# A change to a kernel

A Trainium2 kernel in raw Bass. Each change is traced through the code before it is run; then its result is given, and at the end why.

## The inputs

From the reference program:

~~~python
D_MODEL = 1024
BATCH = 1
SEQ = 256
DEPTH = 2
N_MIXERS = 2
N_HGRN_LAYERS = (DEPTH + 1) // 2
N_DSA_LAYERS = DEPTH // 2
HGRN_EXPAND = 128
HGRN_HEADS = D_MODEL // HGRN_EXPAND
HGRN_DK = HGRN_EXPAND
HGRN_DV = D_MODEL // HGRN_HEADS
HGRN_CHUNK = 32
ATT_HEADS = 16
ATT_HEAD_DIM = D_MODEL // ATT_HEADS
ATT_KV_HEADS = 2
ATT_GROUP = ATT_HEADS // ATT_KV_HEADS
IDX_HEADS = 8
IDX_HEAD_DIM = 64
TOPK_MAX = 256
Q_BLOCK = 128
DSA_SPLITS = (ATT_HEADS * ATT_HEAD_DIM, ATT_KV_HEADS * ATT_HEAD_DIM, ATT_KV_HEADS * ATT_HEAD_DIM,
              IDX_HEADS * IDX_HEAD_DIM, IDX_HEAD_DIM, IDX_HEADS)
DSA_IN_WIDTH = sum(DSA_SPLITS)
REL_BUCKETS = 32
REL_MAX_DIST = 128
D_FF = 2816
CONV_WIDTH = 3
EPS = 1e-6
NEG_BIG = -1e30
TINY = 1e-30
N_A_LAYERS = DEPTH // 2
N_B_LAYERS = DEPTH - N_A_LAYERS
CHUNK = 128
GMLP_HALF = 2 * D_MODEL
GMLP_GROUPS = 16
GMLP_GROUP_DIM = GMLP_HALF // GMLP_GROUPS
N_HEADS = 8
QK_NOPE = 128
QK_ROPE = 64
V_DIM = 128
KV_RANK = 256
Q_RANK = 512
def setup_inputs(seed=0):
    out = dict(first_inputs(seed))
    for name, value in second_inputs(seed + 1).items():
        if name != "x":
            out[name + "_2"] = value
    return out
def setup_inputs(seed=0):
    import zlib
    import numpy as np
    out = dict(_drawn_inputs(seed))
    spreads = {}
    factors = {'ffn_conv_b': 2.789,
     'ffn_post_g_2': 3.678,
     'mix_pre_g_2': 2.957,
     'gmlp_ln_g_2': 6.76,
     'gmlp_ln_b_2': 6.932,
     'gmlp_b_s_2': 4.459,
     'kv_norm_g_2': 4.174,
     'kv_a_norm_g_2': 4.549,
     'mla_q_norm_g_2': 8.0}
    for name, (base, spread) in spreads.items():
        noise = np.random.default_rng([zlib.crc32(name.encode()), seed]).standard_normal(out[name].shape)
        drawn = base * np.exp(spread * noise) if base else spread * noise
        out[name] = __import__('jax').numpy.asarray(drawn.astype(out[name].dtype))
    for name, factor in factors.items():
        out[name] = (out[name] * factor).astype(out[name].dtype)
    return out
~~~

## The kernel

This version passes the check below. Parts that the changes do not touch are left out, as marked.

~~~python
from contextlib import ExitStack
import numpy as np
import concourse.bass as bass
from concourse import mybir
ALU = mybir.AluOpType
ACT = mybir.ActivationFunctionType
F32 = mybir.dt.float32
F32R = mybir.dt.float32r
I32 = mybir.dt.int32
AX_X = mybir.AxisListType.X
P = 128
L = 256
TB = L // P
D = 1024
KT = D // P
# ... lines 16 to 30 left out
G2 = 16
# ... lines 32 to 76 left out
def two_blocks_kernel(nc, T, out):
# ... lines 78 to 85 left out
    def feat(w, a, n=P):
        return [(lambda s: s.rearrange("p (k m) -> p k m", k=KT)[:, :, 0:n], w[:, :, a:a + n])]
    def twice(w, a):
        return two(w, a, a)
    def two(w, a, b):
        v = lambda s, o: s.rearrange("p (k m) -> p k m", k=KT)[:, :, o:o + 64]
# ... lines 92 to 113 left out
    phase("gmlp", [rows(T["gmlp_w_in_2"][0], k, 2048 + hf * D) for hf in range(2) for k in range(8)]
# ... lines 115 to 137 left out
    with ExitStack() as ctx:
# ... lines 139 to 145 left out
        x_hi = sb("x_hi", [P, KT, L], F32R)
        x_lo = sb("x_lo", [P, KT, L], F32R)
        h_hi = sb("h_hi", [P, 2, L], F32R)
        h_lo = sb("h_lo", [P, 2, L], F32R)
# ... lines 150 to 153 left out
        SQ = sb("SQ", [P, KT, L])
# ... lines 155 to 157 left out
        us = sb("us", [P, L])
        ua = sb("ua", [P, L])
        hid = sb("hid", [P, 2, L])
# ... lines 161 to 183 left out
        ps = ctx.enter_context(nc.psum_tensor("ps", [P, 8, 512], F32))
# ... lines 185 to 216 left out
        mask_r = h_hi[:, :, :].rearrange("p a l -> p (a l)")[:, 0:ATT_W]
        ident_r = h_lo[:, 0, 0:P]
# ... lines 219 to 223 left out
        U, V2 = cut(0, G2, L), cut(4 * K1, 2, 2048)
        WS, WST = cut(8 * K1, G2, P), cut(10 * K1, G2, P)
        lng, lnb = cut(12 * K1, 2048), cut(14 * K1, 2048)
        bsB = cut(8 * K1, G2, P)
        lnsum, lnst = cut(16 * K1, 2, 4), cut(16 * K1 + 16, 2, 8)
# ... lines 229 to 237 left out
        near_mask = lambda n: col(cst, CC["level"] + n * BLK, BLK).unsqueeze(1).broadcast_to([P, TB * HG, BLK])
# ... lines 239 to 247 left out
        lo_done = sem("lo_done")
        used = sem("used")
# ... lines 250 to 253 left out
        def S(name):
            if name not in sems:
                sems[name] = sem(name)
            return sems[name]
# ... lines 258 to 290 left out
        def load(sp, c, srcs, n=0, c0=None):
            c0 = c if c0 is None else c0
            s = c0 % RING
            if c0 >= RING:
                sp.wait_ge(lo_done, c - RING + 1)
# ... lines 296 to 299 left out
        def split_hi(act, c0, n=0):
# ... lines 301 to 306 left out
            nc.scalar.activation(w_hi[:, s, :], raw[:, s, :], ACT.Copy).then_inc(hi_done, 1)
        def split_lo(dve, c0, n=0):
# ... lines 309 to 312 left out
            nc.vector.tensor_tensor(w_lo[:, s, :], raw[:, s, :], w_hi[:, s, :].bitcast(F32), ALU.subtract)\
                .then_inc(lo_done, 1)
# ... lines 315 to 320 left out
        def feat_tile(pe, o, c0, m0=0, K=KT, n=0, x_wait=None, xk=0):
            s = c0 % RING
            whi, wlo = wv(s, K)
            for k in range(K):
                if x_wait is not None:
                    pe.wait_ge(*x_tiles("x_lo_done", x_wait, k + 1))
                last = mm3(pe, o, whi[:, k, m0:m0 + P], wlo[:, k, m0:m0 + P], x_hi[:, xk + k, :], x_lo[:, xk + k, :],
# ... lines 328 to 330 left out
        def tok_rows(pe, banks, c0, k, K):
            s = c0 % RING
            for tb in range(TB):
                for hf in range(2):
# ... lines 335 to 337 left out
                    last = mm3(pe, o, x_hi[:, k, t], x_lo[:, k, t], w_hi[:, s, f], w_lo[:, s, f], k == 0, k == K - 1)
            return last
        ENDS = ["hgrn", "ffn0", "dsa", "ffn1", "ffn2", "gmlp", "ffn3", "ffn4", "mla", "ffn5"]
        ORDER = {n: BY_HALF if n in ("hgrn", "ffn0") else BY_ROWS for n in ENDS}
        def out_rows(pe, c0, hi, lo, first, last, name, part=(0, 1, 2, 3)):
            s = c0 % RING
            for i in part:
                tb, hf = ORDER[name][i]
                t = slice(tb * P, tb * P + P)
                f = slice(hf * 512, hf * 512 + 512)
                mm = mm3(pe, ps[:, 4 + 2 * tb + hf, :], hi[:, t], lo[:, t], w_hi[:, s, f], w_lo[:, s, f], first, last)
                if last and i < 3:
                    mm.then_inc(S("acc_bank"), 1)
            return mm
# ... lines 352 to 356 left out
        def pe_turn(pe, n):
            early = n in NORMED
            if early:
                pe.wait_ge(*rows_of(n, 2))
                for k in range(KT):
# ... lines 362 to 373 left out
        def act_turned(act, n, gain, free):
            if free:
                act.wait_ge(used, free)
            for q in range(4):
                act.wait_ge(*once("turned", n, 4, q + 1))
                for k in (2 * q, 2 * q + 1):
                    nc.scalar.activation(x_hi[:, k, :], turn_bank(n, q)[:, (k % 2) * L:(k % 2) * L + L], ACT.Copy,
# ... lines 381 to 396 left out
        def dve_turned(dve, n, gain):
            for q in range(4):
                dve.wait_ge(*x_tiles("x_hi_done", n, 2 * q + 2))
                for k in (2 * q, 2 * q + 1):
                    nc.vector.scalar_tensor_tensor(x_lo[:, k, :], turn_bank(n, q)[:, (k % 2) * L:(k % 2) * L + L], vcol(*gain(k)),
                                                   x_hi[:, k, :].bitcast(F32), ALU.mult, ALU.subtract).then_inc(S("x_lo_done"), 1)
# ... lines 403 to 436 left out
        def dve_post(dve, n, name, factor=1.0):
            p = POST.index(n)
            g = gain_rows[n]
            for tb in range(TB):
                for hf in range(2):
# ... lines 442 to 445 left out
                    if not hf:
                        nc.vector.tensor_scalar(f_b[:, tb:tb + 1], f_sq[:, tb, 0:1], 1.0 / (D * factor ** 2), 1e-6 / factor ** 2,
                                                ALU.mult, ALU.add).then_inc(S("f_b"), 1)
# ... lines 449 to 453 left out
                for hf in range(2):
                    f = slice(hf * 512, hf * 512 + 512)
                    nc.vector.scalar_tensor_tensor(H[:, tb, f], sq_flat[:, tb * D + hf * 512:tb * D + hf * 512 + 512],
                                                   f_r[:, tb:tb + 1], H[:, tb, f], ALU.mult, ALU.add).then_inc(S("h_rows"), 1)
# ... lines 458 to 460 left out
        def ffn_sp(sp, f):
            c0 = start[FN[f]]
            def g(i, c, cc):
                load(sp, c, [(lambda s: s.rearrange("p (k m) -> p k m", k=KT), gate_src[f][:, :, bass.ds(i * P, P)])], c0=cc)
            def u(i, c, cc):
                load(sp, c, [(lambda s: s.rearrange("p (k m) -> p k m", k=KT), up_src[f][:, :, bass.ds(i * P, P)])], c0=cc)
# ... lines 467 to 482 left out
        def ffn_pe(pe, f):
# ... lines 484 to 486 left out
            gate_read, up_read = ("gate_read", "up_read") if conv else ("plain_gs", "hid")
            def up_part(i, n, i0):
                par = i0 % 2
                c = tile_chunk(c0, i0)
                for what, read in enumerate((gate_read, up_read)):
                    pe.wait_ge(lo_done, c + what + 1 + RING * n)
# ... lines 493 to 502 left out
            def down_part(i, n, i0, c, part=(0, 1, 2, 3)):
                if 0 in part:
                    pe.wait_ge(lo_done, c + 1 + RING * n)
                    pe.wait_ge(*tile("hid_lo", f, i + 1))
                par = i0 % 2
                mm = out_rows(pe, c, h_hi[:, par, :], h_lo[:, par, :], i0 == 0, i0 == NF - 1, n_, part)
                if 3 in part:
# ... lines 510 to 539 left out
        def ffn_act(act, f):
# ... lines 541 to 543 left out
            def high(i, par):
                act.wait_ge(*tile("hid", f, i + 1))
                nc.scalar.activation(h_hi[:, par, :], hid[:, par, :], ACT.Copy).then_inc(S("hid_hi"), 1)
            def it(i, n, i0):
# ... lines 548 to 550 left out
                if conv:
# ... lines 552 to 556 left out
                    if i0 > 0:
                        high(i - 1, 1 - par)
# ... lines 559 to 562 left out
                if conv:
                    act.wait_ge(*tile("up_read", f, i + 1))
                    nc.scalar.activation(ua[:, :], us[:, :], ACT.Identity, scale=conv_col(2, f, NF + i),
                                         bias=conv_col("b", f, NF + i)).then_inc(S("up_tap"), 1)
                elif i0 > 0:
                    high(i - 1, 1 - par)
# ... lines 569 to 582 left out
            if f == 4:
                for j in range(2):
                    act.wait_ge(S("kc_n"), j + 1)
                    nc.scalar.activation(kc_hi[:, j, :], cA[:, j, :], ACT.Copy, scale=vcol("kv_a_norm_g_2", j)).then_inc(S("kc_hi"), 1)
            root_table(act)
            act.wait_ge(used, c0 + 64)
            high(21, 1)
            for c in (64, 65):
                split_hi(act, c0 + c + HI_AHEAD)
        def low(dve, f, i, par):
            dve.wait_ge(*tile("hid_hi", f, i))
            nc.vector.tensor_tensor(h_lo[:, par, :], hid[:, par, :], h_hi[:, par, :].bitcast(F32), ALU.subtract)\
                .then_inc(S("hid_lo"), 1)
        def conv_dve(dve, f):
# ... lines 597 to 602 left out
            def tap(src, dst, t, tile):
                return nc.vector.scalar_tensor_tensor(dst[:, t:L], src[:, 0:L - t], conv_col(2 - t, f, tile), dst[:, t:L],
                                                      ALU.mult, ALU.add)
            def up_first(i):
                dve.wait_ge(*tile("up_tap", f, i))
                own(-1, i, tap(us[:, :], ua, 1, NF + i - 1))
            def up_second(i):
                own(-1, i)
                own(0, i, tap(us[:, :], ua, 2, NF + i - 1))
            def product(i, par):
                own(0, i)
                dve.wait_ge(*tile("silu", f, i))
                nc.vector.tensor_tensor(hid[:, par, :], sl[:, par, :], ua[:, :], ALU.mult).then_inc(S("hid"), 1)
            def it(i, n, i0):
# ... lines 617 to 636 left out
                nc.vector.tensor_tensor(us[:, :], ps[:, 2 * par + 1, 0:L], R[:, :], ALU.mult).then_inc(S("up_read"), 1)
# ... lines 638 to 648 left out
        def plain_dve(dve, f):
            c0 = start[FN[f]]
            def it(i, n, i0):
# ... lines 652 to 666 left out
                nc.vector.tensor_tensor(hid[:, par, :], ps[:, 2 * par + 1, 0:L], ga[:, :], ALU.mult).then_inc(S("hid"), 1)
            for i in range(3):
                it(i, 0, i)
            if f == 4:
                dve.wait_ge(S("sum_done"), 1)
                nc.vector.tensor_scalar(RT[:, :], ps[:, 7, 0:L], 1.0 / 256, 1e-6, ALU.mult, ALU.add).then_inc(S("kc_v"), 1)
# ... lines 673 to 680 left out
            if f == 4:
                for j in range(2):
                    dve.wait_ge(S("kc_hi"), j + 1)
                    nc.vector.scalar_tensor_tensor(kc_lo[:, j, :], cA[:, j, :], vcol("kv_a_norm_g_2", j),
                                                   kc_hi[:, j, :].bitcast(F32), ALU.mult, ALU.subtract).then_inc(S("kc_lo"), 1)
# ... lines 686 to 695 left out
        lbt = sb("lbt", [P, 4, KT])
# ... lines 697 to 706 left out
        def hgrn_pe(pe):
# ... lines 708 to 719 left out
            for t in range(16):
                pe.wait_ge(lo_done, c0 + t + 1)
# ... lines 722 to 734 left out
            def score(n, g):
# ... lines 736 to 748 left out
                for hd in range(4 * g, 4 * g + 4):
# ... lines 750 to 752 left out
                    for tb in range(TB):
# ... lines 754 to 759 left out
                        elif n == 6:
# ... lines 761 to 770 left out
            def value_rows(k):
                c = c0 + 16 + k
                pe.wait_ge(lo_done, c + 1)
# ... lines 774 to 776 left out
                tok_rows(pe, (4, 5, 6, 7), c, k, KT).then_inc(used, 1)
            def gate_tile(t):
                c = c0 + 24 + t
                pe.wait_ge(lo_done, c + 1)
# ... lines 781 to 807 left out
            def project(j):
                pe.wait_ge(S("hg_oxlo"), j // 2 + 1)
                pe.wait_ge(lo_done, c0 + 33 + j)
                out_rows(pe, c0 + 32 + j, x_hi[:, j, :], x_lo[:, j, :], j == 0, j == KT - 1, "hgrn").then_inc(used, 1)
# ... lines 812 to 831 left out
        def hgrn_act(act):
# ... lines 833 to 835 left out
            nc.scalar.activation(vec[:, 0:16], ps[:, 0, 0:16], ACT.Copy).then_inc(S("gain0"), 1)
# ... lines 837 to 852 left out
            def bounded(g):
# ... lines 854 to 858 left out
                for j in range(4 * g, 4 * g + 4):
                    nc.scalar.activation(kk[:, j, :], kk[:, j, :], ACT.Copy, scale=lbt[:, 3, j:j + 1]).then_inc(S("hg_k"), 1)
            for t in range(16):
                split_hi(act, c0 + t + HI_AHEAD)
                if t == 1:
                    act.wait_ge(S("vec_ps"), 2)
                    nc.scalar.activation(vec[:, 16:VSTAGES * P], ps[:, 5, 16:VSTAGES * P], ACT.Copy).then_inc(S("vec_own"), 1)
# ... lines 866 to 875 left out
            for n in range(8):
                split_hi(act, c0 + 16 + n + HI_AHEAD)
                if n == 6:
                    act.wait_ge(S("pd_zero"), 1)
                    act.wait_ge(S("hg_pred"), 6)
                    for j in range(4):
                        t = slice(BLK * j, BLK * j + BLK)
                        nc.scalar.activation(Pd[t, :, :, t].rearrange("p a b c -> p (a b) c"), Pn[t, :, :], ACT.Copy)\
                            .then_inc(S("hg_pd"), 1)
                if n == 7:
                    act.wait_ge(S("hg_sc"), 14)
                    for m in range(2):
                        nc.scalar.activation(Pd[64 * m:64 * m + 32, :, :, 64 * m + 32:64 * m + 64].rearrange("p a b c -> p (a b) c"),
                                             ps[64 * m:64 * m + 32, 2, :].rearrange("p (a c) -> p a c", c=32), ACT.Copy)\
                            .then_inc(S("hg_pd"), 1)
            act.wait_ge(S("hg_sc"), 16)
            for tb in range(TB):
                nc.scalar.activation(Pd[0:64, tb, :, 64:P], ps[0:64, (3, 0)[tb], :].rearrange("p (a c) -> p a c", c=64), ACT.Copy)\
# ... lines 894 to 897 left out
            for b in range(4):
                nc.scalar.activation(Vh[:, b // 2, (b % 2) * 512:(b % 2) * 512 + 512], ps[:, 4 + b, :], ACT.Copy,
                                     scale=r_tok[:, b // 2:b // 2 + 1]).then_inc(S("hg_v"), 1)
            for hg in range(2):
                act.wait_ge(S("hg_sc"), 17 + hg)
                nc.scalar.activation(flat(P01[:, 4 * hg:4 * hg + 4, :]), ps[:, 1 + hg, :], ACT.Copy).then_inc(S("hg_pd"), 1)
# ... lines 904 to 919 left out
            def highs(g):
                act.wait_ge(S("hg_out"), g + 1)
                nc.scalar.activation(x_hi[:, 2 * g:2 * g + 2, :], og[:, 2 * g:2 * g + 2, :], ACT.Copy).then_inc(S("hg_oxhi"), 1)
# ... lines 923 to 936 left out
            for j in range(1, 8):
                split_hi(act, c0 + 32 + j + HI_AHEAD)
                if j == 2:
                    for n in range(2):
                        act.wait_ge(S("ang"), n + 1)
                        nc.scalar.activation((sinT, cosT)[n][:, :], (us, ua)[n][:, :], ACT.Sin).then_inc(S("trig"), 1)
# ... lines 943 to 948 left out
        def rope_angles(dve):
# ... lines 950 to 953 left out
            for n, (dst, shift) in enumerate(((us, 0.0), (ua, HALF_PI))):
                linked(dve, nc.vector.tensor_scalar(gs[:, 1, :], gs[:, 0, :], float(1 / (2 * np.pi)), shift / (2 * np.pi),
                                                    ALU.mult, ALU.add))
                linked(dve, nc.vector.tensor_scalar(gs[:, 1, :], gs[:, 1, :], ROUND, None, ALU.add))
                linked(dve, nc.vector.tensor_scalar(gs[:, 1, :], gs[:, 1, :], ROUND, None, ALU.subtract))
                linked(dve, nc.vector.scalar_tensor_tensor(dst[:, :], gs[:, 1, :], -TWO_PI_A, gs[:, 0, :], ALU.mult, ALU.add))
                linked(dve, nc.vector.scalar_tensor_tensor(dst[:, :], gs[:, 1, :], -TWO_PI_B, dst[:, :], ALU.mult, ALU.add))
                linked(dve, nc.vector.scalar_tensor_tensor(dst[:, :], gs[:, 1, :], -TWO_PI_C, dst[:, :], ALU.mult, ALU.add))
                linked(dve, nc.vector.tensor_scalar(dst[:, :], dst[:, :], shift, 3.1415925, ALU.add, ALU.min))
                nc.vector.tensor_scalar(dst[:, :], dst[:, :], -3.1415925, None, ALU.max).then_inc(S("ang"), 1)
        def hgrn_dve(dve):
# ... lines 965 to 983 left out
            def widen(n, g):
# ... lines 985 to 988 left out
                dd = lambda i: d[:, :, i:i + 1].broadcast_to([P, 4 * L // (2 * h), h])
# ... lines 990 to 1001 left out
            for t in range(16):
                split_lo(dve, c0 + t + AHEAD)
                if t == 2:
                    dve.wait_ge(S("vec_own"), 1)
                    lb0 = VROW["hgrn_lower_bounds"]
                    nc.vector.tensor_tensor(lbt[:, 0, :], vec[:, lb0:lb0 + KT], vec[:, lb0:lb0 + KT], ALU.subtract)\
# ... lines 1008 to 1011 left out
                if t == 3:
# ... lines 1013 to 1015 left out
                    linked(dve, nc.vector.tensor_tensor(lbt[:, 2, :], lbt[:, 1, :], lbt[:, 1, :], ALU.subtract))
                    nc.vector.tensor_scalar(lbt[:, 3, :], lbt[:, 2, :], -1.0, 1.0, ALU.mult, ALU.add).then_inc(S("lb_done"), 1)
# ... lines 1018 to 1033 left out
            def normalise(hg):
# ... lines 1035 to 1037 left out
                for tb in range(TB):
                    nc.vector.tensor_tensor(on[hg][:, tb, :].rearrange("p (h v) -> p h v", h=4),
                                            ps[:, 4 + 2 * hg + tb, :].rearrange("p (h v) -> p h v", h=4),
                                            oss[:, 2 * hg + tb, :].unsqueeze(2).broadcast_to([P, 4, P]), ALU.mult)\
                        .then_inc(S("hg_onorm"), 1)
            def gated(g):
                two = slice(2 * g, 2 * g + 2)
                dve.wait_ge(S("hg_silu"), g // 2 + 1)
                dve.wait_ge(S("hg_turn"), g + 1)
                nc.vector.scalar_tensor_tensor(flat(og[:, two, :]), ps[:, 1 + g % 2, :], vcol("hgrn_gate_norm", 0),
                                               flat(Gh[:, two, :]), ALU.mult, ALU.mult).then_inc(S("hg_out"), 1)
            def lows(g):
                two = slice(2 * g, 2 * g + 2)
                dve.wait_ge(S("hg_oxhi"), g + 1)
                nc.vector.tensor_tensor(x_lo[:, two, :], og[:, two, :], x_hi[:, two, :].bitcast(F32), ALU.subtract)\
                    .then_inc(S("hg_oxlo"), 1)
            for t in range(8):
# ... lines 1055 to 1059 left out
                if t == 5:
                    normalise(1)
                    gated(0)
                    gated(1)
# ... lines 1064 to 1066 left out
            gated(2)
            gated(3)
# ... lines 1069 to 1075 left out
        def dve_residual(dve, name, h_sem):
            for i, (tb, hf) in enumerate(ORDER[name]):
                acc_complete(dve, name, i)
                f = slice(hf * 512, hf * 512 + 512)
                nc.vector.tensor_tensor(H[:, tb, f], H[:, tb, f], ps[:, 4 + 2 * tb + hf, :], ALU.add).then_inc(h_sem, 1)
        DSA_COUNT = {"lps": 8, "lsb": 16, "mn": 16, "exp": 32, "tps": 16, "pt": 16, "ops": 8, "xhi": 8, "xlo": 8}
        def att_pe(pe, n, NH, per, c_out, logits, value, between):
            def out_part(t, part=(0, 1, 2, 3)):
                return out_rows(pe, c_out + t, x_hi[:, t, :], x_lo[:, t, :], t == 0, t == KT - 1, "mla", part)
            for h in range(-1, NH + 5):
# ... lines 1086 to 1100 left out
                if 0 <= g < NH and g % per == per - 1:
                    t = g // per
                    pe.wait_ge(lo_done, c_out + t + 1)
                    pe.wait_ge(S("at_xlo"), DSA_COUNT["xlo"] + t + 1)
                    if t < KT - 2:
                        out_part(t).then_inc(used, 1)
                    else:
                        out_part(t, (0, 1))
# ... lines 1109 to 1123 left out
            out_part(KT - 2, (2, 3)).then_inc(used, 1)
            out_part(KT - 1, (2, 3)).then_inc(used, 1)
        def att_act(act, n, NH, per, c_out, between):
            for h in range(NH + 5):
                g = h - 4
                if 0 <= g < NH and g % per == per - 1:
# ... lines 1130 to 1133 left out
                    nc.scalar.activation(oS[:, t % 2, :], ps[:, 3, 0:L], ACT.Copy).then_inc(S(f"{n}_osb"), 1)
# ... lines 1135 to 1145 left out
                if 0 <= g < NH:
                    act.wait_ge(S("at_tps"), DSA_COUNT["tps"] + g + 1)
                    nc.scalar.activation(pT[:, g % 2, :], ps[:, 2, 0:ATT_W], ACT.Copy).then_inc(S("at_pt"), 1)
                g = h - 4
                if 0 <= g < NH and g % per == per - 1:
                    t = g // per
                    act.wait_ge(S(f"{n}_osb"), t + 1)
                    nc.scalar.activation(x_hi[:, t, :], oS[:, t % 2, :], ACT.Copy).then_inc(S("at_xhi"), 1)
                    split_hi(act, c_out + t + HI_AHEAD)
        def att_dve(dve, n, NH, per, c_out, scale, bias, between):
            for h in range(NH + 5):
# ... lines 1157 to 1161 left out
                if h < NH:
                    dve.wait_ge(S("at_lps"), DSA_COUNT["lps"] + h + 1)
                    nc.vector.scalar_tensor_tensor(lg[:, h % 2, :], ps[:, h % 2, 0:ATT_W], -scale, bias(dve, h),
                                                   ALU.mult, ALU.subtract).then_inc(S("at_lsb"), 1)
# ... lines 1166 to 1178 left out
                if 0 <= g < NH and g % per == per - 1:
# ... lines 1180 to 1182 left out
                    nc.vector.tensor_tensor(x_lo[:, t, :], oS[:, t % 2, :], x_hi[:, t, :].bitcast(F32), ALU.subtract)\
# ... lines 1184 to 1191 left out
        def dsa_pe(pe):
            c0 = start["dsa"]
            pe_turn(pe, "ds")
            def tile_(t):
                pe.wait_ge(lo_done, c0 + t + 1)
# ... lines 1197 to 1199 left out
            def dots(j):
                for i in range(2):
# ... lines 1202 to 1205 left out
                    elif h < 4:
# ... lines 1207 to 1243 left out
            def logits(j):
# ... lines 1245 to 1247 left out
                elif j >= 3:
# ... lines 1249 to 1288 left out
            def project(j, tb):
                if not tb:
                    pe.wait_ge(lo_done, c0 + DS_TILES + j + 1)
                    pe.wait_ge(S("at_xlo"), j + 1)
                mm = out_rows(pe, c0 + DS_TILES + j, x_hi[:, j, :], x_lo[:, j, :], j == 0, j == KT - 1, "dsa", (2 * tb, 2 * tb + 1))
# ... lines 1294 to 1320 left out
        def dsa_act(act):
# ... lines 1322 to 1324 left out
            nc.scalar.activation(ident_r, c_ident, ACT.Copy).then_inc(S("ident_r"), 1)
# ... lines 1326 to 1330 left out
            for t in range(DS_TILES):
                split_hi(act, c0 + t + HI_AHEAD)
                if t not in ON_DVE:
                    act.wait_ge(used, c0 + t + 1)
                    dst = qI[:, t - 1, :] if t < 5 else vF if t == 6 else qA[:, t - 7, :]
                    nc.scalar.activation(dst, ps[:, t % 4, 0:L], ACT.Copy).then_inc(S("ds_fa"), 1)
                if t == 3:
                    act.wait_ge(S("ds_shift"), 1)
                    nc.scalar.activation(kIu[64:P, :], ps[64:P, 4, 0:L], ACT.Copy).then_inc(S("ds_ku"), 1)
# ... lines 1340 to 1342 left out
                if t == 9:
                    act.wait_ge(S("ds_vps"), 1)
                    act.wait_ge(S("ds_ones"), 1)
                    for tb in range(TB):
                        nc.scalar.activation(vA[:, tb, :, 0:64], ps[:, 4, tb * P:tb * P + P].rearrange("p (g d) -> p g d", g=2),
                                             ACT.Copy, scale=r_tok[:, tb:tb + 1]).then_inc(S("ds_v"), 1)
# ... lines 1349 to 1358 left out
            def turned_probs(j, i):
                act.wait_ge(S("at_tps"), 2 * j + i + 1)
                nc.scalar.activation(pTA[:, i, :], ps[:, 2, 0:ATT_W], ACT.Copy).then_inc(S("at_pt"), 1)
            for i in range(10):
                if 0 <= i - 2 < 8:
                    act.wait_ge(S("da_turn"), i - 1)
                    nc.scalar.activation(x_hi[:, i - 2, :], ps[:, 3, 0:L], ACT.Copy).then_inc(S("at_xhi"), 1)
# ... lines 1366 to 1375 left out
        def dsa_dve(dve):
# ... lines 1377 to 1384 left out
            def weigh(h):
# ... lines 1386 to 1391 left out
                for tb, w in ((0, slice(0, P)), (1, slice(P, ATT_W))):
                    nc.vector.scalar_tensor_tensor(IS[:, w], r[:, w], wI[:, tb, h:h + 1], (IS if h else c_caus)[:, w],
                                                   ALU.mult, ALU.add).then_inc(S("ds_is" if tb else "ds_is0"), 1)
# ... lines 1395 to 1403 left out
                    read(0, kIw)
                if t == 3:
                    dve.wait_ge(S("ds_wps"), 1)
                    for tb in range(TB):
                        x = nc.vector.tensor_scalar(wI[:, tb, :], ps[:, 5, tb * P + 64:tb * P + 72], r_tok[:, tb:tb + 1], W_SCALE,
                                                    ALU.mult, ALU.mult).then_inc(S("ds_ws"), 1)
                    dve.wait_ge(S("ds_ws"), 2)
                    nc.vector.tensor_copy(rc[:, 0, :], wI[:, 0, 0:2]).then_inc(S("ds_w"), 1)
                if t in (4, 5, 6):
                    for h in range(3 * (t - 4), min(3 * (t - 4) + 3, IDX_H)):
                        weigh(h)
                if t == 5:
                    read(5, kA)
                if 6 <= t < 14:
                    round_(t - 6)
            linked(dve, nc.vector.tensor_scalar(maskA, IS, TAKEN / 2, NEG, ALU.is_gt, ALU.mult))
            nc.vector.tensor_tensor(mask_r, maskA, c_caus, ALU.add).then_inc(S("ds_mask"), 1)
            dve.wait_ge(S("in_toe"), 16)
            def parts(j):
                l = lgA[:, j % 2, :]
                return l[:, 0:2 * P].rearrange("p (i w) -> p i w", i=2), l[:, 2 * P:].rearrange("p (i w) -> p i w", i=2)
            def biased(j):
                dve.wait_ge(S("at_lps"), j + 1)
                if not j:
                    dve.wait_ge(S("ds_sc"), 1)
                if j >= 2:
                    dve.wait_ge(S("at_exp"), 4 * j - 4)
                b = L_BANK(j)
                for tb, (a, w, bias) in enumerate(((0, P, toe[:, j:j + 9:8, P - 1::-1]), (P, L, toe[:, j:j + 9:8, ::-1]))):
                    nc.vector.scalar_tensor_tensor(parts(j)[tb], ps[:, b:b + 2, a:a + w], sc[:, tb:tb + 1], bias, ALU.mult,
                                                   ALU.subtract).then_inc(S("at_lsb"), 1)
            def bounds(j):
                for tb in range(TB):
                    dve.wait_ge(S("at_lsb"), 2 * j + tb + 1)
                    nc.vector.tensor_reduce(mnA[:, j % 2, tb, :], parts(j)[tb], axis=AX_X, op=ALU.min).then_inc(S("at_mn"), 1)
            def weigh_out(j):
                dve.wait_ge(S("at_ops"), j + 1)
                o = ps[:, 3, 0:4 * 65].rearrange("p (b i c) -> p b i c", b=TB, i=2)
                linked(dve, nc.vector.reciprocal(rc, o[:, :, :, 64]))
                nc.vector.tensor_tensor(oN.rearrange("p b (i c) -> p b i c", i=2), o[:, :, :, 0:64],
                                        rc.unsqueeze(3).broadcast_to([P, TB, 2, 64]), ALU.mult).then_inc(S("da_on"), 1)
            for j in range(3):
                biased(j)
                bounds(j)
            for i in range(1, 10):
                if 3 <= i < 8:
                    biased(i)
                if 0 <= i - 2 < 8:
                    dve.wait_ge(S("at_xhi"), i - 1)
                    nc.vector.tensor_tensor(x_lo[:, i - 2, :], ps[:, 3, 0:L], x_hi[:, i - 2, :].bitcast(F32), ALU.subtract)\
                        .then_inc(S("at_xlo"), 1)
                if 3 <= i < 8:
                    bounds(i)
                if i >= 2:
                    split_lo(dve, c0 + 16 + i)
                if 0 <= i - 1 < 8:
                    weigh_out(i - 1)
            dve_residual(dve, "dsa", S("h_rows"))
        def mid_act(act):
            for tb in range(TB):
                act.wait_ge(S("h4"), 2 * tb + 2)
                a_linked(act, nc.scalar.activation(sq_flat[:, tb * D:tb * D + D], H[:, tb, :], ACT.Square, accum_out=ss[:, tb:tb + 1]))
                nc.scalar.activation(rt[:, tb:tb + 1], ss[:, tb:tb + 1], ACT.Sqrt, bias=eps6[:, 0:1], scale=1.0 / D)\
                    .then_inc(S("mid_root"), 1)
        def mid_dve(dve):
            dve_residual(dve, "ffn1", S("h4"))
            dve.wait_ge(S("h4"), 4)
            dve.wait_ge(S("in_gain"), GAINS_IN["mid"])
            for tb in range(TB):
                dve.wait_ge(S("mid_root"), tb + 1)
                linked(dve, nc.vector.reciprocal(f_r[:, tb:tb + 1], rt[:, tb:tb + 1]))
                for hf in range(2):
# ... lines 1476 to 1481 stand in the diff
            for hf in range(2):
                if hf:
                    pe.wait_ge(S("gm_wst"), 4)
                for k in range(KT):
                    c = c0 + 8 * hf + k
                    pe.wait_ge(lo_done, c + 1)
                    if not hf:
                        pe.wait_ge(*x_tiles("x_lo_done", "gm", k + 1))
                    tok_rows(pe, V_BANKS[hf], c, k, KT).then_inc(used, 1)
                    if c == c0 + 5:
                        pe.wait_ge(*x_tiles("x_lo_done", "gm", KT))
                        pe.wait_ge(S("gm_ws"), 1)
                        for g in range(G2):
                            mm = pe.transpose(ps[:, V_BANKS[1][g // 4], (g % 4) * P:(g % 4) * P + P], WS[:, g, :], c_ident)
                            if g % 4 == 3:
                                mm.then_inc(S("gm_wps"), 1)
# ... lines 1498 to 1503 stand in the diff
                    pe.wait_ge(S("gm_v"), t + 3)
# ... lines 1505 to 1533 stand in the diff
            c0 = start["gmlp"]
            act_turned(act, "gm", lambda j: ("mix_pre_g_2", j), c0)
            act_roots(act, "gm")
            def values(hf):
                act.wait_ge(used, c0 + 8 + 8 * hf)
                for tb in range(TB):
                    for q in range(2):
                        nc.scalar.activation(V2[:, tb, hf * D + q * 512:hf * D + q * 512 + 512], ps[:, V_BANKS[hf][2 * tb + q], :],
                                             ACT.Gelu_apprx_tanh, scale=r_tok[:, tb:tb + 1],
                                             accum_out=lnsum[:, tb, 2 * hf + q:2 * hf + q + 1]).then_inc(S("gm_v"), 1)
            for k in range(KT):
                split_hi(act, c0 + k + HI_AHEAD)
            for b in range(4):
                act.wait_ge(S("gm_wps"), b + 1)
                nc.scalar.activation(WST[:, 4 * b:4 * b + 4, :].rearrange("p a b -> p (a b)"), ps[:, V_BANKS[1][b], :], ACT.Copy)\
                    .then_inc(S("gm_wst"), 1)
            act.wait_ge(*once("row_r", "gm"))
            split_hi(act, c0 + 8 + HI_AHEAD)
            values(0)
# ... lines 1553 to 1560 stand in the diff
                    tb = t - 1
                    act.wait_ge(S("gm_mean"), tb + 1)
                    if tb:
                        act.wait_ge(S("gm_var"), tb)
                    nc.scalar.activation(junk, V2[:, tb, :], ACT.Square, bias=lnst[:, tb, 1:2], accum_out=lnst[:, tb, 2:3])\
                        .then_inc(S("gm_var"), 1)
                if t == 3:
                    act.wait_ge(S("gm_var"), 2)
# ... lines 1569 to 1578 stand in the diff
        def gmlp_dve(dve):
            c0 = start["gmlp"]
            dve.wait_ge(S("in_ws"), 16)
            nc.vector.tensor_tensor(WS, WS, c_tri.unsqueeze(1).broadcast_to([P, G2, P]), ALU.mult).then_inc(S("gm_ws"), 1)
            dve_roots(dve, "gm")
            for k in range(16):
                split_lo(dve, c0 + k + AHEAD)
            dve_spread(dve, "gm")
            def means():
                dve.wait_ge(S("gm_v"), 8)
                for tb in range(TB):
                    linked(dve, nc.vector.reduce_sum(lnst[:, tb, 0:1], lnsum[:, tb, :], AX_X))
                    nc.vector.tensor_scalar(lnst[:, tb, 1:2], lnst[:, tb, 0:1], -1.0 / 2048, None, ALU.mult).then_inc(S("gm_mean"), 1)
            def inverse_deviations():
                dve.wait_ge(S("gm_std"), 2)
# ... lines 1594 to 1634 stand in the diff
            pe.matmul(ps[:, bank, 0:L], c_perm, src, start=True, stop=True).then_inc(S(f"{n}_rot"), 1)
        def dve_rope(dve, n, i, x, bank):
            dve.wait_ge(S(f"{n}_rot"), i + 1)
            if i:
                dve.wait_ge(S(f"{n}_rope"), i)
            nc.vector.tensor_tensor(rtmp[:, 0, :], x, cosT[:, :], ALU.mult).then_inc(chain, 1)
            chain_n[0] += 1
            linked(dve, nc.vector.tensor_tensor(rtmp[:, 1, :], ps[:, bank, 0:L], sinT[:, :], ALU.mult))
            nc.vector.tensor_tensor(x, rtmp[:, 0, :], rtmp[:, 1, :], ALU.add).then_inc(S(f"{n}_rope"), 1)
        def kv_pe(pe):
            c0 = start["kv"]
            pe_turn(pe, "kv")
            pe.wait_ge(lo_done, c0 + 3)
            for k in range(KT):
                pe.wait_ge(*x_tiles("x_lo_done", "kv", k + 1))
                for t in range(3):
                    whi, wlo = wv((c0 + t) % RING, KT)
                    mm = mm3(pe, ps[:, KV_BANK[t], 0:L], whi[:, k, :], wlo[:, k, :], x_hi[:, k, :], x_lo[:, k, :], k == 0, k == KT - 1)
                    if k == KT - 1:
                        mm.then_inc(used, 1)
                if k < KT - 1:
                    mm.then_inc(S("kv_k"), 1)
                if k == 5:
                    pe_spread(pe, "kv")
        def kv_act(act):
            c0 = start["kv"]
            act_turned(act, "kv", lambda j: ("kv_norm_g_2", j), c0)
            act_roots(act, "kv")
            for t in range(2):
                split_hi(act, c0 + t + HI_AHEAD)
            for q in range(4):
                if q < 3:
                    act.wait_ge(S("kv_k"), 2 * q + 2)
                else:
                    act.wait_ge(used, c0 + 3)
                for k in (2 * q, 2 * q + 1):
                    nc.scalar.activation(x_hi[:, k, :], turn_bank("kv", q)[:, (k % 2) * L:(k % 2) * L + L], ACT.Copy,
                                         scale=vcol("ffn_pre_g_2", 16 + k)).then_inc(S("x_hi_done"), 1)
            split_hi(act, c0 + 2 + HI_AHEAD)
        def kv_dve(dve):
            c0 = start["kv"]
            split_lo(dve, c0 + AHEAD)
            dve_roots(dve, "kv")
            split_lo(dve, c0 + 1 + AHEAD)
            dve_spread(dve, "kv")
            for q in range(4):
                dve.wait_ge(*x_tiles("x_hi_done", "ffn4", 2 * q + 2))
                for k in (2 * q, 2 * q + 1):
                    nc.vector.scalar_tensor_tensor(x_lo[:, k, :], turn_bank("kv", q)[:, (k % 2) * L:(k % 2) * L + L],
                                                   vcol("ffn_pre_g_2", 16 + k), x_hi[:, k, :].bitcast(F32), ALU.mult,
                                                   ALU.subtract).then_inc(S("x_lo_done"), 1)
            dve.wait_ge(used, c0 + 3)
            nc.vector.tensor_tensor(kr, ps[:, KV_BANK[2], 0:L], R[:, :], ALU.mult).then_inc(S("kv_rin"), 1)
            for t in range(2):
                nc.vector.tensor_tensor(cA[:, t, :], ps[:, KV_BANK[t], 0:L], R[:, :], ALU.mult).then_inc(S("kc_c"), 1)
            split_lo(dve, c0 + 2 + AHEAD)
        QN_BANK = (2, 3, 5, 6, 7, 5, 6, 7)
        def mla_pe(pe):
            c0 = start["mla"]
            def value_chunk(n):
                c = c0 + n
                pe.wait_ge(lo_done, c + 1)
                if n == 0:
                    pe.wait_ge(S("kc_lo"), 2)
                whi, wlo = wv(c % RING, 2)
                for tb in range(TB):
                    t = slice(tb * P, tb * P + P)
                    for k in range(2):
                        mm = mm3(pe, ps[:, 6 * n + tb, :], kc_hi[:, k, t], kc_lo[:, k, t], whi[:, k, :], wlo[:, k, :], k == 0, k == 1)
                mm.then_inc(used, 1)
            value_chunk(0)
            pe_turn(pe, "ml")
            value_chunk(1)
            for t in range(4):
                pe.wait_ge(lo_done, c0 + 2 + t + 1)
# ... lines 1710 to 1717 left out
            def key_tile(h):
                c = c0 + 6 + h // 4
                if h % 4 == 0:
                    pe.wait_ge(lo_done, c + 1)
# ... lines 1722 to 1735 left out
            def rope_tile(t):
                c = c0 + 8 + t // 2
                if t % 2 == 0:
                    pe.wait_ge(lo_done, c + 1)
                mm = feat_tile(pe, ps[:, t, 0:L], c, m0=(t % 2) * P, K=4, x_wait="mq" if t == 0 else None, xk=4)
                mm.then_inc(used if t % 2 else S("ml_part"), 1)
            def query_tile(h):
                c = c0 + 10 + h // 2
                if h % 2 == 0:
                    pe.wait_ge(lo_done, c + 1)
                if h < 2:
                    pe.wait_ge(S("ml_rin"), 3 + h)
                elif h < 5:
# ... lines 1749 to 1772 left out
            def between(h):
                if h < 5:
                    query_tile(h + 3)
                elif h == 5:
# ... lines 1777 to 1779 left out
        def mla_act(act):
            c0 = start["mla"]
            def value_rows(n):
                act.wait_ge(used, c0 + n + 1)
                for tb in range(TB):
                    nc.scalar.activation(vm[:, tb, n * 512:n * 512 + 512], ps[:, 6 * n + tb, :], ACT.Copy).then_inc(S("kv_v"), 1)
# ... lines 1786 to 1795 left out
            def key(h):
                act.wait_ge(used if h % 4 == 3 else S("kv_part"), c0 + 7 + h // 4 if h % 4 == 3 else 3 * (h // 4) + h % 4 + 1)
                nc.scalar.activation(kn[:, h, :], ps[:, 4 + h % 4, 0:L], ACT.Copy).then_inc(S("kv_kn"), 1)
# ... lines 1799 to 1803 left out
            for j in range(4):
                act.wait_ge(S("mq_n"), j + 1)
                nc.scalar.activation(x_hi[:, 4 + j, :], cA[:, j, :], ACT.Copy, scale=vcol("mla_q_norm_g_2", j)).then_inc(S("x_hi_done"), 1)
# ... lines 1807 to 1809 left out
            for t in range(4):
# ... lines 1811 to 1813 left out
                nc.scalar.activation(qr[:, t, :], ps[:, t, 0:L], ACT.Copy).then_inc(S("ml_rin"), 1)
            def query(h):
# ... lines 1816 to 1818 left out
                nc.scalar.activation(qn[:, h, :], ps[:, QN_BANK[h], 0:L], ACT.Copy).then_inc(S("ml_q"), 1)
# ... lines 1820 to 1826 left out
        def mla_dve(dve):
# ... lines 1828 to 1842 left out
            for j in range(4):
                dve.wait_ge(*x_tiles("x_hi_done", "mq", j + 1))
                nc.vector.scalar_tensor_tensor(x_lo[:, 4 + j, :], cA[:, j, :], vcol("mla_q_norm_g_2", j), x_hi[:, 4 + j, :].bitcast(F32),
                                               ALU.mult, ALU.subtract).then_inc(S("x_lo_done"), 1)
# ... lines 1847 to 1858 left out
        for name, n in VECS:
# ... lines 1860 to 1863 left out
            elif nd == 1:
                v = ap.rearrange("(n p) -> n p", p=P)
            elif nd == 2:
# ... lines 1867 to 1902 left out
        def _(pool):
# ... lines 1904 to 1912 left out
            pool.dma_start(pos_i[:, :], T["positions_2"].broadcast_to([P, L])).then_inc(S("in_pos"), 16)
# ... lines 1914 to 1916 left out
            for b in range(BUCKETS):
                lo, hi = edges[b], edges[b + 1]
                u0, u1 = P - 1 + lo if b else 0, P - 1 + hi + (b == BUCKETS - 1)
                nc.gpsimd.tensor_copy(toe_r[:, u0:u1], toe_b[:, b:b + 1].broadcast_to([NH_A, u1 - u0])).then_inc(S("toe_r"), 1)
# ... lines 1921 to 1927 left out
            def gain(n, src):
                pool.dma_start(gain_rows[n], src.broadcast_to([P, D])).then_inc(S("in_gain"), 16)
# ... lines 1930 to 1934 left out
            pool.dma_start(lng, T["gmlp_ln_g_2"].broadcast_to([P, 2048])).then_inc(S("in_ln"), 16)
            pool.dma_start(lnb, T["gmlp_ln_b_2"].broadcast_to([P, 2048])).then_inc(S("in_ln"), 16)
            pool.wait_ge(S("gm_wps"), 4)
            pool.dma_start(bsB.rearrange("p a b -> p (a b)"), T["gmlp_b_s_2"].rearrange("a g t -> a (g t)").broadcast_to([P, 2048]))\
                .then_inc(S("in_ln"), 16)
            pool.wait_ge(S("gm_ln"), 8)
# ... lines 1941 to 1947 left out
            nc.gpsimd.tensor_tensor(R2[:, :], RT[:, :], mhalf[:, 0:1].broadcast_to([P, L]), ALU.pow).then_inc(S("kc_r"), 1)
# ... lines 1949 to 2039 left out
~~~

## The check

Each version is built for the chip and then run in the instruction-level simulator with its race detector on. The run must end, and the outputs must be finite and agree with the reference within bounds. A version can fail by a data race, a semaphore race, a deadlock, NaN or inf, wrong values, a read of memory that it has not written, or a refusal by the build. The simulator fills memory that was never written with NaN and refuses most reads of bytes that still belong to an earlier tile.

## Change 1, to the kernel above

~~~diff
--- before.py
+++ after.py
@@ -1476,6 +1476,8 @@
                     f = slice(hf * 512, hf * 512 + 512)
                     nc.vector.scalar_tensor_tensor(H[:, tb, f], H[:, tb, f], f_r[:, tb:tb + 1], gain_rows["mid"][:, f],
                                                    ALU.mult, ALU.mult).then_inc(S("h_rows"), 1)
+        def gated(g):
+            return (h_hi[:, g, :], h_lo[:, g, :]) if g < 2 else (x_hi[:, g % KT, :], x_lo[:, g % KT, :])
         def gmlp_pe(pe):
             c0 = start["gmlp"]
             pe_turn(pe, "gm")
@@ -1498,6 +1500,19 @@
             pe.wait_ge(S("gm_v"), 4)
             pe_spread(pe, "gm")
             pe.wait_ge(*once("r_done", "gm"))
+            def out_part(k, part=(0, 1, 2, 3)):
+                hi, lo = gated(k)
+                return out_rows(pe, c0 + 32 + k, hi, lo, k == 0, k == G2 - 1, "gmlp", part)
+            def spatial(g):
+                if g % 4 == 0:
+                    pe.wait_ge(S("gm_ln"), 2 * (g // 4) + 2)
+                if g < 4:
+                    pe.wait_ge(S("gm_us"), 13 + g)
+                else:
+                    pe.wait_ge(S("gm_sv"), g - 3)
+                for tb in range(TB):
+                    mm = pe.matmul(ps[:, g % 4, tb * P:tb * P + P], V2[:, tb, g * P:g * P + P], WST[:, g, :], start=True, stop=True)
+                mm.then_inc(S("gm_sp"), 1)
             for t in range(16):
                 pe.wait_ge(lo_done, c0 + 17 + t)
                 if t in (2, 3):
@@ -1505,29 +1520,20 @@
                 if t >= 4:
                     pe.wait_ge(S("gm_us"), t - 3)
                 feat_tile(pe, ps[:, t % 4, 0:L], c0 + 16 + t).then_inc(used, 1)
-            pe.wait_ge(S("gm_us"), 16)
+                if t == 14:
+                    spatial(0)
+                    spatial(1)
             pe.wait_ge(S("gm_v"), 8)
-            LAG = 2
-            def out_part(k, part=(0, 1, 2, 3)):
-                return out_rows(pe, c0 + 32 + k, x_hi[:, k % KT, :], x_lo[:, k % KT, :], k == 0, k == G2 - 1, "gmlp", part)
-            for g in range(G2 + LAG):
-                if g < G2:
-                    if g % 4 == 0:
-                        pe.wait_ge(S("gm_ln"), 2 * (g // 4) + 2)
-                    if g >= 4:
-                        pe.wait_ge(S("gm_sv"), g - 3)
-                    for tb in range(TB):
-                        mm = pe.matmul(ps[:, g % 4, tb * P:tb * P + P], V2[:, tb, g * P:g * P + P], WST[:, g, :],
-                                       start=True, stop=True)
-                    mm.then_inc(S("gm_sp"), 1)
-                if g >= LAG:
-                    k = g - LAG
-                    pe.wait_ge(lo_done, c0 + 33 + k)
-                    pe.wait_ge(S("gm_glo"), k + 1)
-                    if k < G2 - 2:
-                        out_part(k).then_inc(used, 1)
-                    else:
-                        out_part(k, (0, 1))
+            spatial(2)
+            for k in range(G2):
+                pe.wait_ge(lo_done, c0 + 33 + k)
+                pe.wait_ge(S("gm_glo"), k + 1)
+                if k < G2 - 2:
+                    out_part(k).then_inc(used, 1)
+                else:
+                    out_part(k, (0, 1))
+                if k + 3 < G2:
+                    spatial(k + 3)
             out_part(G2 - 2, (2, 3)).then_inc(used, 1)
             out_part(G2 - 1, (2, 3)).then_inc(used, 1)
         def gmlp_act(act):
@@ -1553,8 +1559,13 @@
             for k in range(1, KT):
                 split_hi(act, c0 + 8 + k + HI_AHEAD)
             values(1)
+            def high(g):
+                act.wait_ge(S("gm_g"), g + 1)
+                nc.scalar.activation(gated(g)[0], hid[:, g % 2, :], ACT.Copy).then_inc(S("gm_ghi"), 1)
             for t in range(16):
                 split_hi(act, c0 + 16 + t + HI_AHEAD)
+                if t == 15:
+                    high(0)
                 act.wait_ge(S("gm_us"), t + 1)
                 nc.scalar.activation(U[:, t, :], gs[:, t % 2, :], ACT.Gelu_apprx_tanh).then_inc(S("gm_u"), 1)
                 if t in (1, 2):
@@ -1569,10 +1580,11 @@
                     for tb in range(TB):
                         nc.scalar.activation(lnst[:, tb, 3:4], lnst[:, tb, 2:3], ACT.Sqrt, bias=eps5[:, 0:1], scale=1.0 / 2048)\
                             .then_inc(S("gm_std"), 1)
+            high(1)
             for g in range(G2):
+                if g + 2 < G2:
+                    high(g + 2)
                 split_hi(act, c0 + 32 + g + HI_AHEAD)
-                act.wait_ge(S("gm_g"), g + 1)
-                nc.scalar.activation(x_hi[:, g % KT, :], hid[:, g % 2, :], ACT.Copy).then_inc(S("gm_ghi"), 1)
             root_table(act)
             act_post(act, "gp", "gmlp")
             early_square(act, "ffn3")
@@ -1594,41 +1606,59 @@
                 for tb in range(TB):
                     linked(dve, nc.vector.reciprocal(lnst[:, tb, 4:5], lnst[:, tb, 3:4]))
                 dve.wait_ge(S("in_ln"), 48)
-            def layer_norm(q):
+            def layer_norm(q, part=range(6)):
                 w = slice(q * 512, q * 512 + 512)
                 v = [V2[:, tb, w] for tb in range(TB)]
                 step = lambda x: x.then_inc(S("gm_step"), 1)
-                for tb in range(TB):
-                    step(nc.vector.tensor_scalar(v[tb], v[tb], lnst[:, tb, 1:2], lnst[:, tb, 4:5], ALU.add, ALU.mult))
-                for tb in range(TB):
-                    dve.wait_ge(S("gm_step"), 4 * q + tb + 1)
-                    step(nc.vector.tensor_tensor(v[tb], v[tb], lng[:, w], ALU.mult))
-                for tb in range(TB):
-                    dve.wait_ge(S("gm_step"), 4 * q + tb + 3)
-                    nc.vector.tensor_tensor(v[tb], v[tb], lnb[:, w], ALU.add).then_inc(S("gm_ln"), 1)
+                for n in part:
+                    tb = n % 2
+                    if n < 2:
+                        step(nc.vector.tensor_scalar(v[tb], v[tb], lnst[:, tb, 1:2], lnst[:, tb, 4:5], ALU.add, ALU.mult))
+                    elif n < 4:
+                        dve.wait_ge(S("gm_step"), 4 * q + tb + 1)
+                        step(nc.vector.tensor_tensor(v[tb], v[tb], lng[:, w], ALU.mult))
+                    else:
+                        dve.wait_ge(S("gm_step"), 4 * q + tb + 3)
+                        nc.vector.tensor_tensor(v[tb], v[tb], lnb[:, w], ALU.add).then_inc(S("gm_ln"), 1)
+            def front(g):
+                dve.wait_ge(S("gm_sp"), g + 1)
+                b = bsB[:, g, :].unsqueeze(1).broadcast_to([P, TB, P])
+                sv = (us, ua)[g % 2]
+                nc.vector.tensor_tensor(sv[:, :].rearrange("p (b t) -> p b t", b=TB),
+                                        ps[:, g % 4, 0:L].rearrange("p (b t) -> p b t", b=TB), b, ALU.add).then_inc(S("gm_sv"), 1)
+                dve.wait_ge(S("gm_sv"), g + 1)
+                dve.wait_ge(S("gm_u"), g + 1)
+                if g >= 2:
+                    dve.wait_ge(S("gm_glo"), g - 1)
+                nc.vector.tensor_tensor(hid[:, g % 2, :], sv[:, :], U[:, g, :], ALU.mult).then_inc(S("gm_g"), 1)
+            def back(g):
+                dve.wait_ge(S("gm_ghi"), g + 1)
+                hi, lo = gated(g)
+                nc.vector.tensor_tensor(lo, hid[:, g % 2, :], hi.bitcast(F32), ALU.subtract).then_inc(S("gm_glo"), 1)
             for t in range(16):
                 split_lo(dve, c0 + 16 + t + AHEAD)
                 if t == 0:
                     means()
+                if t == 15:
+                    front(0)
                 dve.wait_ge(used, c0 + 17 + t)
                 if t >= 2:
                     dve.wait_ge(S("gm_u"), t - 1)
                 nc.vector.tensor_tensor(gs[:, t % 2, :], ps[:, t % 4, 0:L], R[:, :], ALU.mult).then_inc(S("gm_us"), 1)
                 if t == 4:
                     inverse_deviations()
-                if t in (5, 8, 11, 14):
+                if t in (5, 8, 11):
                     layer_norm((t - 5) // 3)
+            front(1)
+            back(0)
             for g in range(G2):
+                if g + 2 < G2:
+                    front(g + 2)
+                if g + 1 < G2:
+                    back(g + 1)
+                if g < 6:
+                    layer_norm(3, (g,))
                 split_lo(dve, c0 + 32 + g + AHEAD)
-                dve.wait_ge(S("gm_sp"), g + 1)
-                b = bsB[:, g, :].unsqueeze(1).broadcast_to([P, TB, P])
-                nc.vector.tensor_tensor(us[:, :].rearrange("p (b t) -> p b t", b=TB),
-                                        ps[:, g % 4, 0:L].rearrange("p (b t) -> p b t", b=TB), b, ALU.add).then_inc(S("gm_sv"), 1)
-                dve.wait_ge(S("gm_sv"), g + 1)
-                nc.vector.tensor_tensor(hid[:, g % 2, :], us[:, :], U[:, g, :], ALU.mult).then_inc(S("gm_g"), 1)
-                dve.wait_ge(S("gm_ghi"), g + 1)
-                nc.vector.tensor_tensor(x_lo[:, g % KT, :], hid[:, g % 2, :], x_hi[:, g % KT, :].bitcast(F32), ALU.subtract)\
-                    .then_inc(S("gm_glo"), 1)
             dve_post(dve, "gp", "gmlp")
         def pe_rope(pe, n, i, src, bank):
             pe.wait_ge(S(f"{n}_rin"), i + 1)
~~~

### Trace

1. The diff, in order.
 - New `gated(g)`: `h_hi/h_lo[:, g]` for g < 2, otherwise `x_hi/x_lo[:, g % KT]`.
 - gmlp_pe: `out_part` and `spatial(g)` (bank g % 4, waits on `gm_ln`, `gm_us`, `gm_sv`) are defined earlier. `spatial(0)` and `spatial(1)` run after U tile 14, `spatial(2)` after the loop, and `spatial(k+3)` after `out_part(k)`.
 - gmlp_act: `high(g)` is issued at t == 15, once after the loop, then as `high(g+2)` ahead of `split_hi`.
 - gmlp_dve: `layer_norm` takes parts, and q = 3 moves into the out loop. `front`/`back` alternate `us`/`ua` and `hid`. `split_lo` moves to the end of the trip.

2. PSUM banks 0 to 3. U tile t writes bank t % 4 and DVE reads it with `gm_us` as the increment. `spatial(0)` writes bank 0, last held by tile 12, whose read makes `gm_us` 13; the wait is `13 + g` = 13. `spatial(1)` waits 14 (tile 13), `spatial(2)` waits 15 (tile 14, bank 2), and `spatial(3)` waits 16 (tile 15, bank 3). Tile 15 itself waits `gm_us` >= 12, which is tile 11 in bank 3. From g = 4 the wait is `gm_sv` >= g-3: `spatial(4)` needs `front(0)`'s read of bank 0, and `spatial(15)` needs 12, which is `front(11)`. During `front(0)` the PE may be writing bank 3, a different bank. Every reuse is covered.

3. The removed block held `pe.wait_ge(S("gm_us"), 16)`. Is anything left bare? `gm_us` 16 is now taken by `spatial(3)`. Banks 4 to 7 belong to `out_part`, and the retained `pe.wait_ge(S("gm_v"), 8)` stands before the first one, so all evacuations by `values` precede it. For banks 2 and 3 the early `gm_v` waits of 5 and 6 at t = 2, 3 remain. `V_BANKS` is left out, but no bank's first reuse moved ahead of its `gm_v` wait.

4. Operands of the projection. At t == 15 ACT writes `h_hi[:, 0]` while the PE may still read `x_hi` for tile 15; these are different tensors. The first `x_hi` write is `high(2)`, waiting `gm_g` >= 3, hence `front(2)`, hence `gm_sp` >= 3. `spatial(2)` follows tile 15 on the PE, and the Trainium skill's TensorE page states that matmuls complete in program order. So slot 2 is free, and `x_lo` follows through `gm_ghi`. Slots 0 and 1 are first written at g = 8 and 9, later still. Slot reuse: `high(10)` writes slot 2, read by `out_part(2)`; `gm_sp` >= 11 comes from `spatial(10)`, issued after `out_part(7)`. For g = 15, slot 7, `spatial(15)` follows `out_part(12)`, past `out_part(7)`. Closed.

5. Are `h_hi/h_lo` idle? The previous user is ffn2's `down_part` on the PE, ahead of all gmlp matmuls; `high(0)` depends on `gm_sp`. The next user, ffn3's `high`, waits on `hid` of ffn3, fed by PE tiles after the gmlp projections. The tensors are F32R, and the `low` function already writes and bitcasts them so; `out_rows` receives the same 2-D slices as `down_part`. Legal.

6. `us`/`ua` and `hid` rotation. Could `front(2)` overwrite `us` while `front(0)`'s multiply is reading? Between them is `back(0)`, which waits `gm_ghi` >= 1, which followed `gm_g` >= 1, the multiply's completion. In general `front(g+2)` follows `back(g)`. The add-to-multiply RAW keeps `gm_sv` >= g+1. `hid[g % 2]` waits `gm_glo` >= g-1, meaning `back(g-2)` complete and, through it, `high(g-2)`. For `front(3)` the value is 2, and `back(1)` was issued in trip 0. For `front(15)` it is 14, and `back(13)` was issued in trip 12. `ua` has no other printed user inside gmlp. `gs` and `U` keep their `gm_u` waits; `front(g)` adds `gm_u` >= g+1.

7. `layer_norm` counts. For q = 0..2 the range(6) order gives the same steps: 4 on `gm_step`, 2 on `gm_ln`. For q = 3, trips 0 and 1 raise `gm_step` to 13, 14; trips 2 and 3 wait 13, 14 and raise it to 15, 16; trips 4 and 5 wait 15, 16 and make `gm_ln` 7, 8. `spatial(12)` waits 2*3+2 = 8, `spatial(0)` 2, `spatial(4)` 4 and `spatial(8)` 6. The q = 3 columns 1536..2047 are not touched by groups below 12. Pool's wait for `gm_ln` >= 8 before reusing the area is still the last LN read.

8. Start-up deadlock. DVE at t = 15: `split_lo`, then `front(0)` waits `gm_sp` >= 1. The PE needs `gm_ln` >= 2 (t = 5) and `gm_us` >= 13 (t = 12), both earlier on DVE. `spatial(1)` needs t = 13. ACT at t = 15 does its split before `high(0)`; it has passed `gm_us` >= 15 from DVE t = 14. DVE then takes tile 15, which needs `lo_done` c0+32, supplied ahead. ACT's `gm_us` >= 16 follows. `front(1)`, then `back(0)` on `gm_ghi` 1: reached.

9. Steady deadlock, trip g. DVE `front(g+2)` needs `spatial(g+2)`, after `out_part(g-1)`, which needs `gm_glo` >= g (`back(g-1)`, DVE trip g-2) and the low half of chunk 32+g-1. DVE's trip g-1 has already issued chunk 32+g-1+AHEAD, enough for any AHEAD >= 0, and ACT has issued 32+g-1+HI_AHEAD. So does `high(g+2)` before `split_hi(32+g+HI_AHEAD)` starve anything? Only if AHEAD exceeded HI_AHEAD, which the ACT and DVE loops elsewhere, paired trip for trip, exclude. Slot release: the old ACT loop split before its own `high(g)`, so its `split_hi` could not require `out_part(g)`; `out_part(g-1)` now needs only earlier `back`s. Middle trip g = 8: `front(10)` waits on `out_part(7)`, which needs `back(7)` from trip 6. Last: `back(15)` in trip 14 waits `high(15)` from ACT trip 13. The lines inside `split_hi`/`split_lo` and the AHEAD constants are left out, but nothing becomes circular.

10. Ends and start data. `out_part(14)` and `(15)` keep their (0,1) then (2,3) order, so `acc_bank` counts are unchanged. `bsB` is read first in `front(0)`, after the `in_ln` >= 48 wait at t = 4. hgrn's local `gated` shadows the new name only inside its own function. No allocation was added.

11. Weighing. No fault was found. The riskiest new access is ACT's overwrite of `x_hi[:, 2]` by `high(2)` while U tile 15 may still read it; `spatial(2)` standing behind tile 15 and `gm_sp` >= 3 in `front(2)` close it. The residual risk lies in the omitted ring constants. The forecast is that the version passes.

Verdict before the run: it passes the check (chance of passing: 90 in 100).

### Result

The version passed the check. It also gave the right result on a Trainium2 chip.

## Why change 1 passed

A near version failed with a data race:

~~~text
RaceCondition: Single-core race (core 0)
WRITE(x_hi) without proper synchronization with prior op READ(x_hi) which is PE instruction #6532, but this WRITE is only synchronized with PE instructions through #6528.
Prior Instruction I-9827 :  PE Matmult out=[dt.float32@ps_set+1536:[[4096, 128], [1, 256]]] in=[dt.float32r@x_hi_set:[[2048, 128], [1, 256]], dt.float32r@w_lo_set+4096:[[6144, 128], [1, 128]]] start_tensor_calc=False stop_tensor_calc=False tile_size=(128, 128) tile_position=(0, 0) 
[cut]
~~~

From that version to this one:

~~~diff
--- before.py
+++ after.py
@@ -1477,4 +1477,6 @@
                     nc.vector.scalar_tensor_tensor(H[:, tb, f], H[:, tb, f], f_r[:, tb:tb + 1], gain_rows["mid"][:, f],
                                                    ALU.mult, ALU.mult).then_inc(S("h_rows"), 1)
+        def gated(g):
+            return (h_hi[:, g, :], h_lo[:, g, :]) if g < 2 else (x_hi[:, g % KT, :], x_lo[:, g % KT, :])
         def gmlp_pe(pe):
             c0 = start["gmlp"]
@@ -1500,5 +1502,6 @@
             pe.wait_ge(*once("r_done", "gm"))
             def out_part(k, part=(0, 1, 2, 3)):
-                return out_rows(pe, c0 + 32 + k, x_hi[:, k % KT, :], x_lo[:, k % KT, :], k == 0, k == G2 - 1, "gmlp", part)
+                hi, lo = gated(k)
+                return out_rows(pe, c0 + 32 + k, hi, lo, k == 0, k == G2 - 1, "gmlp", part)
             def spatial(g):
                 if g % 4 == 0:
@@ -1559,5 +1562,5 @@
             def high(g):
                 act.wait_ge(S("gm_g"), g + 1)
-                nc.scalar.activation(x_hi[:, g % KT, :], hid[:, g % 2, :], ACT.Copy).then_inc(S("gm_ghi"), 1)
+                nc.scalar.activation(gated(g)[0], hid[:, g % 2, :], ACT.Copy).then_inc(S("gm_ghi"), 1)
             for t in range(16):
                 split_hi(act, c0 + 16 + t + HI_AHEAD)
@@ -1621,13 +1624,16 @@
                 dve.wait_ge(S("gm_sp"), g + 1)
                 b = bsB[:, g, :].unsqueeze(1).broadcast_to([P, TB, P])
-                nc.vector.tensor_tensor(us[:, :].rearrange("p (b t) -> p b t", b=TB),
+                sv = (us, ua)[g % 2]
+                nc.vector.tensor_tensor(sv[:, :].rearrange("p (b t) -> p b t", b=TB),
                                         ps[:, g % 4, 0:L].rearrange("p (b t) -> p b t", b=TB), b, ALU.add).then_inc(S("gm_sv"), 1)
                 dve.wait_ge(S("gm_sv"), g + 1)
                 dve.wait_ge(S("gm_u"), g + 1)
-                nc.vector.tensor_tensor(hid[:, g % 2, :], us[:, :], U[:, g, :], ALU.mult).then_inc(S("gm_g"), 1)
+                if g >= 2:
+                    dve.wait_ge(S("gm_glo"), g - 1)
+                nc.vector.tensor_tensor(hid[:, g % 2, :], sv[:, :], U[:, g, :], ALU.mult).then_inc(S("gm_g"), 1)
             def back(g):
                 dve.wait_ge(S("gm_ghi"), g + 1)
-                nc.vector.tensor_tensor(x_lo[:, g % KT, :], hid[:, g % 2, :], x_hi[:, g % KT, :].bitcast(F32), ALU.subtract)\
-                    .then_inc(S("gm_glo"), 1)
+                hi, lo = gated(g)
+                nc.vector.tensor_tensor(lo, hid[:, g % 2, :], hi.bitcast(F32), ALU.subtract).then_inc(S("gm_glo"), 1)
             for t in range(16):
                 split_lo(dve, c0 + 16 + t + AHEAD)
~~~

The easiest break is the first gated slice, which ACT may now write before the last U tile is finished. `high(0)` waits `gm_g` >= 1, which comes from `front(0)`, which waits `gm_sp` >= 1. That count is reached by `spatial(0)`, issued after U tile 14 and ahead of tile 15, so nothing orders `high(0)` after tile 15's reads of `x_hi`.

The near version still wrote `x_hi[:, g % KT, :]` there. Its message names a PE read at `x_hi` offset 0, with output at `ps_set+1536`: 3 x 512, bank 3, 256 columns, which fits tile 15 at k = 0. The write is likely `high(0)`; "through #6528" likely marks the end of `spatial(0)`, with `spatial(1)`'s two matmuls and two of tile 15 after it.

Here `gated` sends g = 0 and 1 to `h_hi`/`h_lo`, idle between ffn2 and ffn3. The first `x_hi` write is `high(2)`, behind `front(2)` and `gm_sp` >= 3, and `spatial(2)` stands after tile 15. The Trainium skill's TensorE page says matmuls complete in program order. The rule, from message and code: an increment issued before the last read does not cover it; a write on another engine is safe once it waits on an increment carried by the last reading matmul or by a later one.

The `us`/`ua` pair and the `gm_glo` wait came in the same step; no run tests them apart.

The trace in hindsight. Step 4 decided it: it separates `h_hi` from tile 15's `x_hi`, which is what the near version lacked, and it puts `high(2)` behind `spatial(2)`, an order that the near version already had. Step 9 rested on left-out lines: that AHEAD does not exceed HI_AHEAD was inferred from paired loops, and the bodies of `split_hi` and `split_lo` are not printed. Step 3 leaned on the unprinted `V_BANKS`, and step 7's remark on Pool reusing the layer-norm area leaned on unprinted Pool lines. The simulator pass settles those doubts for the checker. The chip run gave the right result, but it does not prove each ordering.

To carry over. When a consumer stage is started before the last producer tile on the PE, check that the increment its buffer write waits on is carried by that tile's last read or by a later matmul, and otherwise that the early slices go to a buffer the tile does not read.
